# A change to a kernel

A Trainium2 kernel in raw Bass. Each change is traced through the code before it is run; then its result is given, and at the end why.

## The inputs

From the reference program:

~~~python
D_MODEL = 1024
BATCH = 1
SEQ = 256
DEPTH = 2
CHUNK = 64
EPS = 1e-6
N_BRANCHES = 2
D_CONV = D_MODEL
CONV_KERNEL = 31
D_POOL = D_MODEL
POOL_WINDOWS = (2, 4, 8, 16)
N_POOL_GROUPS = len(POOL_WINDOWS)
POOL_GROUP = D_POOL // N_POOL_GROUPS
D_IN = 2 * D_CONV + D_POOL + N_BRANCHES * D_MODEL
N_MOD = 6
PEER_HEADS = 8
PEER_NKEYS = 128
PEER_EXPERTS = PEER_NKEYS * PEER_NKEYS
PEER_DKEY = 256
PEER_DHALF = PEER_DKEY // 2
PEER_TOPK = 16
PEER_BLOCK = 128
kernel_name = "hybrid_gated_conv_pool_peer_encoder"
_drawn_inputs = setup_inputs
def setup_inputs(seed: int = 0) -> dict:
    key = jax.random.key(seed)
    ks = jax.random.split(key, 24)
    f32 = jnp.float32
    L, D = DEPTH, D_MODEL
    nrm = lambda k, shape, s: jax.random.normal(k, shape, f32) * s
    return {
        "x": nrm(ks[0], (BATCH, SEQ, D), 1.0),
        "c": nrm(ks[1], (BATCH, D), 1.0),
        "ada_w": nrm(ks[2], (L, D, N_MOD * D), 0.5 * D ** -0.5),
        "ada_b": nrm(ks[3], (L, N_MOD * D), 0.02),
        "norm1_g": 1.0 + nrm(ks[4], (L, D), 0.05),
        "w_in": nrm(ks[5], (L, D, D_IN), D ** -0.5),
        "b_in": nrm(ks[6], (L, D_IN), 0.02),
        "conv_w": nrm(ks[7], (L, CONV_KERNEL, D_CONV), CONV_KERNEL ** -0.5),
        "conv_b": nrm(ks[8], (L, D_CONV), 0.02),
        "conv_ln_g": 1.0 + nrm(ks[9], (L, D_CONV), 0.05),
        "conv_ln_b": nrm(ks[10], (L, D_CONV), 0.02),
        "w_conv_out": nrm(ks[11], (L, D_CONV, D), D_CONV ** -0.5),
        "pool_w": nrm(ks[12], (L, N_POOL_GROUPS, POOL_GROUP, POOL_GROUP), POOL_GROUP ** -0.5),
        "pool_scale": 0.5 + nrm(ks[13], (L, D_POOL), 0.1),
        "w_out": nrm(ks[14], (L, D, D), D ** -0.5),
        "b_out": nrm(ks[15], (L, D), 0.02),
        "norm2_g": 1.0 + nrm(ks[16], (L, D), 0.05),
        "peer_wq": nrm(ks[17], (L, D, PEER_HEADS * PEER_DKEY), D ** -0.5),
        "peer_keys": nrm(ks[18], (L, PEER_HEADS, 2, PEER_NKEYS, PEER_DHALF), PEER_DHALF ** -0.5),
        "peer_u": nrm(ks[19], (L, PEER_EXPERTS, D), D ** -0.5),
        "peer_v": nrm(ks[20], (L, PEER_EXPERTS, D), 1.0),
        "final_g": 1.0 + nrm(ks[21], (D,), 0.05),
    }
def setup_inputs(seed=0):
    import zlib
    import numpy as np
    out = dict(_drawn_inputs(seed))
    spreads = {}
    factors = {'b_in': 3.423, 'conv_b': 2.781, 'conv_ln_b': 3.377}
    for name, (base, spread) in spreads.items():
        noise = np.random.default_rng([zlib.crc32(name.encode()), seed]).standard_normal(out[name].shape)
        drawn = base * np.exp(spread * noise) if base else spread * noise
        out[name] = __import__('jax').numpy.asarray(drawn.astype(out[name].dtype))
    for name, factor in factors.items():
        out[name] = (out[name] * factor).astype(out[name].dtype)
    return out
~~~

## The kernel

This version passes the check below. Parts that the changes do not touch are left out, as marked.

~~~python
import numpy as np
import concourse.bass as bass
from concourse import mybir
from concourse.alu_op_type import AluOpType as ALU
from contextlib import ExitStack
F32 = mybir.dt.float32
F32R = mybir.dt.float32r
U32 = mybir.dt.uint32
ACT = mybir.ActivationFunctionType
AX = mybir.AxisListType
P = 128
D = 1024
T = 256
DEPTH = 2
KD = D // P
KP = 3
KV = KD - KP
TT = T // P
TAPS = 31
PADC = TAPS - 1
WINDOWS = (2, 4, 8, 16)
PADP = 16
HEADS = 8
HP = 2 * HEADS
NKEYS = 128
TOPK = 16
CHUNKS = NKEYS
EPS = 1e-6
NEG = -3.0e38
SLOTS = 4
SLOT = 2048
SEC = 1024
NB = SEC // SLOTS
CPS = 2
CSEC = SLOTS * CPS
USECS = CHUNKS // CSEC
N_ADA, N_IN = 6, 5
S_ADA01 = 0
S_X = 2
S_CO = 10
S_OUT = 11
S_Y = 12
S_Q1 = 14
S_U = 15
S_V = S_U + USECS
N_SEC = S_V + USECS
W_IN, W_CO, W_OUT, W_Q, N_W = 0, 16, 24, 32, 48
X_SECTIONS = ((("in", 0), ("in", 1), ("ada", 8), ("ada", 9)),
# ... lines 49 to 55 left out
Y_SECTIONS = ((("ada", 20), ("ada", 21), ("q", 0), ("q", 1)),
              (("q", 2), ("q", 3), ("ada", 22), ("ada", 23)))
Y_PLACE = {block: (S_Y + i, s) for i, slots in enumerate(Y_SECTIONS) for s, block in enumerate(slots)}
X_PLACE = {block: (S_X + i, s) for i, slots in enumerate(X_SECTIONS) for s, block in enumerate(slots)}
def place(n):
    if n < W_CO:
        return X_PLACE["in", n // 2]
    if n < W_Q:
        return (S_CO if n < W_OUT else S_OUT), n % 8 // 2
    if n < W_Q + KD:
        return Y_PLACE["q", (n - W_Q) // 2]
    return S_Q1, n % 8 // 2
V_N1, V_BIN, V_CB, V_LG, V_LB, V_PS, V_BO, V_N2 = 0, 8, 48, 56, 64, 72, 80, 88
ROWS_A = 96
V_ADAB, V_C, V_FG = ROWS_A, ROWS_A + 48, ROWS_A + 56
ROWS_B = 64
NVEC = ROWS_A + ROWS_B
M_SH1, M_SC1, M_G1, M_SH2, M_SC2, M_G2 = (KD * i for i in range(6))
TG = 4
NTG = T // TG
TB = 8
TV = 2
def build(nc, x, c, ada_w, ada_b, norm1_g, w_in, b_in, conv_w, conv_b, conv_ln_g, conv_ln_b, w_conv_out,
          pool_w, pool_scale, w_out, b_out, norm2_g, peer_wq, peer_keys, peer_u, peer_v, final_g, out):
    ctx = ExitStack()
    with ctx:
        def sb(name, shape, dt=F32, stack=ctx):
            return stack.enter_context(nc.sbuf_tensor(name, shape, dt))
        def sem(name):
            return ctx.enter_context(nc.semaphore(name))
        ring = sb("ring", [P, SLOTS, SLOT])
        x_t = sb("x_t", [P, KD, T])
        ident = sb("ident", [P, P])
        mean_w = sb("mean_w", [P, P])
        iota = sb("iota", [P, P])
        vecs = sb("vecs", [P, DEPTH * NVEC])
        lv = sb("lv", [P, NVEC])
        st_hi = sb("st_hi", [P, 2, D], F32R)
        st_lo = sb("st_lo", [P, 2, D], F32R)
        c_act = sb("c_act", [P, KD])
        mod = sb("mod", [P, 6 * KD])
# ... lines 97 to 99 left out
        eps = sb("eps", [P, 1])
        ones = sb("ones", [P, 1])
        own = sb("own", [P, 2, TB * TG])
        ps = ctx.enter_context(nc.psum_tensor("ps", [P, 8, 512], F32))
        def tile(j):
            return ps[:, j % 4, 0:T]
        def co_tile(j):
            return ps[:, 4 + j % 2, 0:T]
        def pair(j):
            return ps[:, j // 2, (j % 2) * T:(j % 2 + 1) * T]
        def weight_tile(s, j):
            return ring[:, s, :].rearrange("p (k n) -> p k n", k=KD)[:, :, (j % 2) * P:(j % 2 + 1) * P]
        def by_group(v):
            return v.rearrange("p (k n) -> p k n", k=KD)
# ... lines 114 to 116 left out
        h = sb("h", [P, KD, T], stack=mix)
        sq = sb("sq", [P, KD, T], stack=mix)
        scaled = sb("scaled", [P, KD, T], stack=mix)
        u_pad = sb("u_pad", [P, KD, PADC + T], stack=mix)
        conv = sb("conv", [P, KD, T], stack=mix)
        p_pad = sb("p_pad", [P, KD, PADP + T], stack=mix)
        y_parts = ExitStack()
        y_hi = sb("y_hi", [P, KD, T], F32R, stack=y_parts)
        y_lo = sb("y_lo", [P, KD, T], F32R, stack=y_parts)
        y_parts.close()
        win_a = sb("win_a", [P, KD, PADP + T], stack=mix)
        win_b = sb("win_b", [P, KD, PADP + T], stack=mix)
        gate_a, gate_b, q_t = gates_q[:, 0:KD, :], gates_q[:, KD:2 * KD, :], gates_q
        pool_out = sb("pool_out", [P, KD, T], stack=mix)
        val_y = sb("val_y", [P, KD, T], stack=mix)
        keys_n = scaled[:, :, :].rearrange("p k (a n) -> p (k a) n", a=2)
        xn = val_y
        tap_p = scaled[:, 0:2 * KP, :].rearrange("p (b k) t -> p b k t", b=2)
        ada_acc = [v.rearrange("p k t -> p (k t)")[:, at:at + SEC] for v, at in (
            (pool_out, 0), (pool_out, SEC), (pool_out, 0), (pool_out, SEC), (val_y, 0), (u_pad, 0))]
        pw = sb("pw", [P, KD, 2 * P], stack=mix)
        cw_n = sb("cw_n", [124, 2, P], stack=mix)
        cw = sb("cw", [P, 2 * 124], stack=mix)
        root = sb("root", [P, T], stack=mix)
        rs = sb("rs", [P, T], stack=mix)
        rows = sb("rows", [P, 2 * DEPTH, P], stack=mix)
        mix.close()
        gs = sb("gs", [P, CHUNKS * T])
        idx_t = sb("idx_t", [P, 3, T])
        part = ExitStack()
# ... lines 147 to 154 left out
        R0 = 96 * T
        def tail(at, n, dt=F32):
            v = gs[:, R0 + at:R0 + at + n]
            return v if dt is F32 else v.bitcast(dt)
# ... lines 159 to 179 left out
        ring_full = [sem(f"ring_full{s}") for s in range(SLOTS)]
# ... lines 181 to 184 left out
        out_done = sem("out_done")
        consts_ready = sem("consts_ready")
        start_mm = sem("start_mm")
        vecs_ready = sem("vecs_ready")
        c_ready = sem("c_ready")
        x_ready = sem("x_ready")
        setup_mm = sem("setup_mm")
        setup_ready = sem("setup_ready")
        rs_ready = sem("rs_ready")
        xn_ready = sem("xn_ready")
        h_hi_ready = sem("h_hi_ready")
        ada_part = sem("ada_part")
        ada_mm = sem("ada_mm")
        w_hi = sem("w_hi")
        w_lo = sem("w_lo")
        part_mm = sem("part_mm")
        glu_ready = sem("glu_ready")
        tap_ready = sem("tap_ready")
        tap_added = sem("tap_added")
        sqc_ready = sem("sqc_ready")
        sq2_ready = sem("sq2_ready")
        sum_ready = sem("sum_ready")
        x_hi_ready = sem("x_hi_ready")
        y_out = sem("y_out")
        mod_ready = sem("mod_ready")
        sq_ready = sem("sq_ready")
        mean_mm = sem("mean_mm")
        root_ready = sem("root_ready")
        scaled_ready = sem("scaled_ready")
        h_ready = sem("h_ready")
# ... lines 215 to 254 left out
        def kview(w):
            return w.rearrange("l (k p) n -> l p k n", p=P)
# ... lines 257 to 260 left out
        pw_v = pool_w.rearrange("l g (k p) d -> l p (g k) d", p=P)
        def slot_done(eng, s, l, section, i=0):
            eng.wait_ge(slot_read[s], (l * N_SEC + i) + (section + 2))
        passed = sem("passed")
        def wait_alone(eng, semaphore, value):
            eng.wait_ge(semaphore, value)
            eng.sem_inc(passed, 1)
        block = ctx.enter_context(nc.Block())
        @block.sync
        def _(sp):
            sp.dma_start(val_y[:, :, :].rearrange("p (a k) t -> p a (k t)", a=TT),
                         x[0].rearrange("(a p) d -> p a d", p=P)).then_inc(x_in, 16)
            def load(l, first, i, s, dst, src):
                sp.wait_ge(slot_read[s], (l * N_SEC + i) + (first + 1))
                sp.dma_start(dst, src).then_inc(ring_full[s], 16)
            def stream(l, first, count, source):
                with sp.Fori(0, count) as i:
                    for s in range(SLOTS):
                        load(l, first, i, s, *source(i, s))
            def columns(l, w):
                return lambda i, s: (ring[:, s, :].rearrange("p (k n) -> p k n", k=KD),
                                     w[l, :, :, bass.ds(i * SEC + s * NB, NB)])
            def experts(l, w):
                return lambda i, s: (ring[:, s, :].rearrange("p (c d) -> p c d", c=CPS),
                                     w[l, :, bass.ds(i * CSEC + s * CPS, CPS), :])
            with sp.Fori(0, DEPTH) as l:
                def plain(first, w, section):
                    for s in range(SLOTS):
                        load(l, first, 0, s, *columns(l, w)(section, s))
# ... lines 290 to 309 left out
        def _(pool):
# ... lines 311 to 321 left out
            with pool.Fori(0, DEPTH) as l:
# ... lines 323 to 328 left out
                for tap in range(1, TAPS):
                    pool.wait_ge(tap_ready, l * TAPS + (tap + 1))
                    pool.tensor_tensor(conv[:, KV:KD, :], conv[:, KV:KD, :], tap_p[:, tap % 2, :, :],
                                       ALU.add).then_inc(tap_added, 1)
                    pool.drain()
                wait_alone(pool, z_out, l * (N_IN * KD) + (4 + 3 * KD))
                pool.drain()
                def window(dst, src, g, lo, shift):
                    k = 2 * g
                    end = PADP + T
                    pool.tensor_tensor(dst[:, k:KD, lo:end], src[:, k:KD, lo:end],
                                       src[:, k:KD, lo - shift:end - shift], ALU.add)
                    pool.drain()
# ... lines 342 to 364 left out
                def away_rows(i, n):
                    pool.wait_ge(hot2_ready, (l * NTG + i * TB) + (n + 1))
                    pool.tensor_tensor(
                        away[:, n % 2, :, :], iota[:, :].unsqueeze(1).broadcast_to([P, TG, P]),
                        idx_t[:, 2, bass.ds(i * (TB * TG) + n * TG, TG)].unsqueeze(2).broadcast_to([P, TG, P]),
                        ALU.subtract).then_inc(away_ready, 1)
                def weight_turn(i, last=False):
                    for n in range(TB):
                        if not (last and n == TB - 1):
                            away_rows(i, n + 1)
                        pool.wait_ge(hot1_eq, (l * NTG + i * TB) + (n + 1))
                        pool.tensor_tensor(
                            hot1[:, n % 2, TV:TG, :], hot1[:, n % 2, TV:TG, :],
                            idx_t[:, 1, bass.ds(i * (TB * TG) + n * TG + TV, TG - TV)].unsqueeze(2).broadcast_to(
                                [P, TG - TV, P]), ALU.mult).then_inc(hot1_weighted, 1)
# ... lines 380 to 384 left out
        def _(act):
            for l in range(DEPTH):
                at = 0
                for w, n in ((norm1_g, 8), (b_in, 40), (conv_b, 8), (conv_ln_g, 8), (conv_ln_b, 8),
                             (pool_scale, 8), (b_out, 8), (norm2_g, 8)):
                    act.dma_start(rows[at:at + n, 2 * l, :], w[l].rearrange("(r p) -> r p", p=P)).then_inc(rows_in, 16)
                    at += n
                act.dma_start(rows[0:48, 2 * l + 1, :], ada_b[l].rearrange("(r p) -> r p", p=P)).then_inc(rows_in, 16)
                act.dma_start(rows[48:56, 2 * l + 1, :], c[0].rearrange("(r p) -> r p", p=P)).then_inc(rows_in, 16)
                act.dma_start(rows[56:64, 2 * l + 1, :], final_g.rearrange("(r p) -> r p", p=P)).then_inc(rows_in, 16)
            act.sem_inc(z_out, 4)
            act.sem_inc(hot2_ready, 2)
            act.sem_inc(s_act, 2)
            act.sem_inc(ut_hi, 2)
            act.wait_ge(vecs_ready, 1)
            act.activation(c_act[:, :], vecs[:, V_C:V_C + KD], ACT.Silu).then_inc(c_ready, 1)
            def norm_root(l, n, per):
                act.activation(sq[:, :, :], x_t[:, :, :], ACT.Square).then_inc(sq_ready, 1)
                act.wait_ge(mean_mm, l * per + n)
                act.activation(root[:, :], ps[:, 6, 0:T], ACT.Sqrt, bias=eps[:, 0:1]).then_inc(root_ready, 1)
            def tap_product(l, tap):
                if tap == 0:
                    act.wait_ge(glu_ready, l * KD + KD)
                for k in range(KV, KD if tap < TAPS else KV):
                    w, u = cw[:, tap * KD + k:tap * KD + k + 1], u_pad[:, k, tap:tap + T]
                    if tap == 0:
                        last = act.activation(conv[:, k, :], u, ACT.Identity, bias=lv[:, V_CB + k:V_CB + k + 1], scale=w)
                    else:
                        if k == KV and tap > 2:
                            act.wait_ge(tap_added, l * (TAPS - 1) + (tap - 2))
                        last = act.activation(tap_p[:, tap % 2, k - KV, :], u, ACT.Copy, scale=w)
                    if k == KD - 1:
                        last.then_inc(tap_ready, 1)
            def square(l, j):
                act.wait_ge(x_sum, l * KD + (j + 1))
                act.activation(sq[:, j, :], x_t[:, j, :], ACT.Square).then_inc(sq2_ready, 1)
            def round_w(l, n):
                section, s = place(n)
                if n % 2 == 0:
                    act.wait_ge(ring_full[s], l * (N_SEC * 16) + (section + 1) * 16)
                act.wait_ge(part_mm, l * N_W + (n + 1))
                act.activation(by_group(st_hi[:, n % 2, :]), weight_tile(s, n), ACT.Copy).then_inc(w_hi, 1)
            with act.Fori(0, DEPTH) as l:
                act.wait_ge(x_ready, l + 1)
                for i in range(2):
                    act.dma_start(cw_n[:, i, :], cw_v[l, 124 * i:124 * i + 124, :]).then_inc(small_in, 16)
                for i in range(2):
                    act.dma_start(keys_n[:, KD * i:KD * (i + 1), :],
                                  keys_v[l, :, KD * i:KD * (i + 1), :]).then_inc(small_in, 16)
                act.dma_start(pw[:, :, :], pw_v[l]).then_inc(small_in, 16)
                norm_root(l, 1, 3)
                round_w(l, 0)
                round_w(l, 1)
                act.wait_ge(mod_ready, l * 3 + 1)
                act.wait_ge(xn_ready, l + 1)
                for k in range(KD):
                    act.activation(h_hi[:, k, :], xn[:, k, :], ACT.Identity, bias=mod[:, M_SH1 + k:M_SH1 + k + 1],
                                   scale=amp[:, 0, k:k + 1]).then_inc(h_hi_ready, 1)
                act.wait_ge(h_ready, l * KD + KD)
                for i, (dst, func) in enumerate(((val_y, ACT.Identity), (sq, ACT.Sigmoid), (p_pad, ACT.Identity),
                                                 (gate_a, ACT.Sigmoid), (gate_b, ACT.Sigmoid))):
                    for j in range(KD):
                        n = i * KD + j
# ... lines 448 to 455 left out
                        act.activation(o, tile(j), func,
                                       bias=lv[:, V_BIN + n:V_BIN + n + 1]).then_inc(z_out, 1)
                        if n >= W_CO:
                            for tap in (2 * (n - W_CO), 2 * (n - W_CO) + 1):
                                tap_product(l, tap)
                for k in range(KD):
                    act.wait_ge(cen_ready, l * KD + (k + 1))
                    act.activation(sq[:, k, :], conv[:, k, :], ACT.Square).then_inc(sqc_ready, 1)
                round_w(l, W_CO)
                act.wait_ge(mean_mm, l * 3 + 2)
                act.activation(root[:, :], ps[:, 6, 0:T], ACT.Sqrt, bias=eps[:, 0:1]).then_inc(root_ready, 1)
                for k in range(KD):
                    act.wait_ge(scaled_ready, l * (2 * KD) + (k + 1))
                    act.activation(conv[:, k, :], scaled[:, k, :], ACT.Silu, bias=lv[:, V_LB + k:V_LB + k + 1],
                                   scale=lv[:, V_LG + k:V_LG + k + 1]).then_inc(conv_act, 1)
                for n in range(W_CO + 1, W_OUT + 1):
                    round_w(l, n)
                act.wait_ge(mod_ready, l * 3 + 2)
                for j in range(KD):
# ... lines 475 to 477 left out
                    act.activation(scaled[:, j, :], tile(j), ACT.Identity, bias=g1b[:, j:j + 1],
                                   scale=mod[:, M_G1 + j:M_G1 + j + 1]).then_inc(res_ready, 1)
                    if j:
                        square(l, j - 1)
                square(l, KD - 1)
                round_w(l, W_Q)
                round_w(l, W_Q + 1)
                act.wait_ge(mean_mm, l * 3 + 3)
                act.activation(root[:, :], ps[:, 6, 0:T], ACT.Sqrt, bias=eps[:, 0:1]).then_inc(root_ready, 1)
                for k in range(KD):
                    act.wait_ge(scaled_ready, l * (2 * KD) + (KD + k + 1))
                    act.activation(h_hi[:, k, :], scaled[:, k, :], ACT.Identity,
                                   bias=mod[:, M_SH2 + k:M_SH2 + k + 1]).then_inc(h_hi_ready, 1)
                for j in range(HP):
                    if 0 < j < HP - 1:
                        round_w(l, W_Q + j + 1)
                    act.wait_ge(part_mm, l * N_W + (W_Q + j + 3))
                    act.activation(q_t[:, j, :], tile(j), ACT.Copy).then_inc(q_out, 1)
                act.wait_ge(score_mm, l * TT + 2)
                act.activation(scores[:, HP * P:2 * HP * P].rearrange("p (b n) -> p b n", n=512),
                               ps[:, 4:8, :], ACT.Copy).then_inc(score_a, 1)
                def round_u(sec, n):
                    sec, n = sec + n // CSEC, n % CSEC
                    cc, b = sec * CSEC + n, n % 2
                    if b == 0:
                        act.wait_ge(ut_mm, (l * (CHUNKS // 2) + sec * (CSEC // 2)) + (n // 2 + 1))
                    else:
                        slot_done(act, n // CPS, l, S_U, sec)
                    act.wait_ge(s_mm, (l * CHUNKS + cc) + 1)
                    act.activation(st_hi[:, b, :].rearrange("p (a n) -> p a n", a=2),
                                   ps[:, 2 * b:2 * b + 2, :], ACT.Copy).then_inc(ut_hi, 1)
                def gelu(cc, b):
                    act.wait_ge(s_mm, (l * CHUNKS + cc) + 3)
                    act.activation(gs[:, bass.ds(cc * T, T)], ps[:, 4 + b, 0:T], ACT.Gelu).then_inc(s_act, 1)
                def u_section(i, last=False):
                    for n in range(CSEC):
                        if not (last and n == CSEC - 1):
                            round_u(i, n + 1)
                        gelu(i * CSEC + n, n % 2)
# ... lines 517 to 524 left out
                with act.Fori(0, NTG // TB) as i:
                    for n in range(TB):
# ... lines 527 to 530 left out
                        act.wait_ge(w_mm, (l * NTG + i * TB) + (n + 1))
                        act.activation(hot2[:, b, :, :], away[:, b, :, :], ACT.Relu, bias=1.0,
                                       scale=-1.0).then_inc(hot2_ready, 1)
                act.wait_ge(w_used, l * NTG + (NTG + 2))
                with act.Fori(0, USECS) as i:
                    for n in range(CSEC):
                        b = n % 2
                        if n % CPS == 0:
                            act.wait_ge(ring_full[n // CPS], (l * N_SEC + i) * 16 + (S_V + 1) * 16)
                        act.wait_ge(pv_mm, (l * CHUNKS + i * CSEC) + (n + 1))
                        act.activation(st_hi[:, b, :], ring[:, n // CPS, b * D:(b + 1) * D], ACT.Copy)
                        act.activation(p_hi[:, b, :], gs[:, bass.ds(i * (CSEC * T) + n * T, T)],
                                       ACT.Copy).then_inc(v_hi_ready, 1)
                act.wait_ge(pv_mm, l * CHUNKS + (CHUNKS + 2))
                act.activation(o_sb[:, 0, :].rearrange("p (a n) -> p a n", a=2), ps[:, 0:2, :], ACT.Copy).then_inc(o_a, 1)
            act.wait_ge(x_ready, DEPTH + 1)
            norm_root(0, 3 * DEPTH + 1, 0)
            act.wait_ge(o_mm, DEPTH + 1)
            act.activation(o_sb[:, 0, :].rearrange("p (a n) -> p a n", a=2), ps[:, 0:2, :], ACT.Copy).then_inc(fin_ready, 1)
        @block.vector
        def _(dve):
            dve.sem_inc(ut_lo, 2)
            dve.sem_inc(w_used, 2)
            dve.wait_ge(start_mm, 1)
            for l in range(DEPTH):
                dve.tensor_copy(vecs[:, l * NVEC:l * NVEC + ROWS_A], ps[:, 2 * l, 0:ROWS_A])
                last = dve.tensor_copy(vecs[:, l * NVEC + ROWS_A:(l + 1) * NVEC], ps[:, 2 * l + 1, 0:ROWS_B])
            last.then_inc(vecs_ready, 1)
            dve.wait_ge(start_mm, 2)
            dve.tensor_copy(x_t[:, :, :].rearrange("p (b c) t -> p b (c t)", c=2), ps[:, 4:8, :]).then_inc(x_ready, 1)
            def norm_scale(l, n, gain):
                dve.wait_ge(root_ready, n)
                dve.reciprocal(rs[:, :], root[:, :])
                dve.drain()
                for k in range(KD):
                    dve.scalar_tensor_tensor(scaled[:, k, :], x_t[:, k, :], gain(k), rs[:, :], ALU.mult,
                                             ALU.mult).then_inc(scaled_ready, 1)
            wait_alone(dve, c_ready, 1)
            with dve.Fori(0, DEPTH) as l:
                dve.wait_ge(x_ready, l + 1)
                dve.tensor_copy(lv[:, :], vecs[:, bass.ds(l * NVEC, NVEC)])
                dve.memset(u_pad[:, :, 0:PADC], 0.0)
                def ada_steps(section, s, dst, ks=range(KD)):
                    o = dst.rearrange("p (s n) -> p s n", s=2)
                    for k in ks:
                        w = ring[:, s:s + 2, k * NB:(k + 1) * NB]
                        if k == 0:
                            dve.wait_ge(ring_full[s], l * (N_SEC * 16) + (section + 1) * 16)
                            dve.wait_ge(ring_full[s + 1], l * (N_SEC * 16) + (section + 1) * 16)
                            last = dve.tensor_scalar(o, w, c_act[:, 0:1], None, ALU.mult)
                        else:
                            dve.drain()
                            last = dve.scalar_tensor_tensor(o, w, c_act[:, k:k + 1], o, ALU.mult, ALU.add)
                        if k == KD - 1:
                            last.then_inc(slot_read[s], 1)
                            dve.drain().then_inc(slot_read[s + 1], 1)
                            dve.drain().then_inc(ada_part, 1)
                def ada_half(a, q):
                    acc = ada_acc[a]
                    return acc[:, q * 2 * NB:(q + 1) * 2 * NB]
                def ada_between(n, at, section, s, dst):
                    if at <= n < at + 4:
                        ada_steps(section, s, dst, (2 * (n - at), 2 * (n - at) + 1))
                def rest_w(n):
                    section, s = place(n)
                    dve.wait_ge(w_hi, l * N_W + (n + 1))
                    dve.tensor_tensor(by_group(st_lo[:, n % 2, :]), weight_tile(s, n),
                                      by_group(st_hi[:, n % 2, :]).bitcast(F32),
                                      ALU.subtract).then_inc(slot_read[s] if n % 2 else w_lo, 1)
                def take_mod(a0, a1):
                    dve.wait_ge(ada_mm, l * (2 * N_ADA) + 2 * a1)
                    dve.tensor_tensor(mod[:, a0 * KD:a1 * KD], ps[:, 7, a0 * KD:a1 * KD],
                                      lv[:, V_ADAB + a0 * KD:V_ADAB + a1 * KD], ALU.add)
                    dve.drain()
                ada_steps(S_ADA01, 0, ada_half(0, 0))
                ada_steps(S_ADA01, 2, ada_half(0, 1))
                ada_steps(S_ADA01 + 1, 0, ada_half(1, 0))
                dve.wait_ge(root_ready, l * 3 + 1)
                dve.reciprocal(rs[:, :], root[:, :]).then_inc(rs_ready, 1)
                ada_steps(S_ADA01 + 1, 2, ada_half(1, 1))
                dve.wait_ge(setup_mm, l + 1)
                dve.tensor_copy(cw[:, :], ps[:, 4, 0:2 * 124])
                dve.tensor_copy(keys_t[:, :, :].rearrange("p (b c) n -> p b (c n)", c=4), ps[:, 0:4, :]).then_inc(setup_ready, 1)
                take_mod(0, 2)
                dve.scalar_tensor_tensor(amp[:, 0, :], mod[:, M_SC1:M_SC1 + KD], 1.0, lv[:, V_N1:V_N1 + KD], ALU.add,
                                         ALU.mult).then_inc(mod_ready, 1)
                dve.drain()
                rest_w(0)
                dve.wait_ge(xn_ready, l + 1)
                for k in range(KD):
                    dve.tensor_scalar(h[:, k, :], xn[:, k, :], amp[:, 0, k:k + 1],
                                      mod[:, M_SH1 + k:M_SH1 + k + 1], ALU.mult, ALU.add).then_inc(h_ready, 1)
                dve.drain()
                for k in range(KD):
                    dve.wait_ge(h_hi_ready, l * (2 * KD) + (k + 1))
                    last = dve.tensor_tensor(h_lo[:, k, :], h[:, k, :], h_hi[:, k, :].bitcast(F32), ALU.subtract)
                last.then_inc(x_lo_ready, 1)
                for n in range(W_CO):
                    if n:
                        rest_w(n)
                    ada_between(n, 1, *X_PLACE["ada", 8], ada_half(2, 0))
                    ada_between(n, 9, *X_PLACE["ada", 10], ada_half(2, 1))
                for j in range(KD):
                    dve.wait_ge(z_out, l * (N_IN * KD) + (4 + KD + j + 1))
                    dve.tensor_tensor(u_pad[:, j, PADC:PADC + T], val_y[:, j, :], sq[:, j, :], ALU.mult).then_inc(glu_ready, 1)
                dve.drain()
                for k in range(KV):
# ... lines 638 to 649 left out
                for k in range(KV):
                    dve.scalar_tensor_tensor(conv[:, k, :], u_pad[:, k, TAPS - 1:TAPS - 1 + T],
                                             cw[:, (TAPS - 1) * KD + k:(TAPS - 1) * KD + k + 1], conv[:, k, :],
                                             ALU.mult, ALU.add).then_inc(conv_ready, 1)
                ada_steps(*X_PLACE["ada", 18], ada_half(4, 1), (3, 4))
                dve.wait_ge(cen_mm, l + 1)
                for k in range(KD):
                    dve.tensor_tensor(conv[:, k, :], conv[:, k, :], ps[:, 5, 0:T], ALU.subtract).then_inc(cen_ready, 1)
                ada_steps(*X_PLACE["ada", 18], ada_half(4, 1), (5, 6, 7))
                dve.wait_ge(root_ready, l * 3 + 2)
                dve.reciprocal(rs[:, :], root[:, :])
                dve.drain()
# ... lines 662 to 690 left out
                dve.scalar_tensor_tensor(amp[:, 1, :], mod[:, M_SC2:M_SC2 + KD], 1.0, lv[:, V_N2:V_N2 + KD],
                                         ALU.add, ALU.mult).then_inc(mod_ready, 1)
                for j in range(KD):
                    if j + 1 < KD:
                        rest_w(W_OUT + j + 1)
                    dve.wait_ge(res_ready, l * KD + (j + 1))
                    dve.tensor_tensor(x_t[:, j, :], x_t[:, j, :], scaled[:, j, :], ALU.add).then_inc(x_sum, 1)
                ada_steps(*Y_PLACE["ada", 20], ada_half(5, 0))
                rest_w(W_Q)
# ... lines 700 to 714 left out
                def rest_u(cc, b):
                    dve.wait_ge(ut_hi, (l * CHUNKS + cc) + 3)
                    dve.tensor_tensor(st_lo[:, b, :].rearrange("p (a n) -> p a n", a=2), ps[:, 2 * b:2 * b + 2, :],
                                      st_hi[:, b, :].bitcast(F32).rearrange("p (a n) -> p a n", a=2),
                                      ALU.subtract).then_inc(ut_lo, 1)
                def top8(values, at):
                    dve.max(best_v[:, at:at + 8], values)
                    dve.drain()
                    dve.max_index(best_i[:, at:at + 8], best_v[:, at:at + 8], values)
                def without(values, spare):
                    dve.match_replace(out=spare, in_to_replace=best_v[:, 0:8], in_values=values, imm_value=NEG)
                    dve.drain()
# ... lines 727 to 800 left out
                def own_rows(first, n):
                    dve.drain()
                    dve.tensor_copy(own[:, :, 0:n], idx_t[:, 0:2, bass.ds(first, n)])
                    dve.drain()
                def hot_rows(n):
                    dve.tensor_tensor(
                        hot1[:, n % 2, TV:TG, :], iota[:, :].unsqueeze(1).broadcast_to([P, TG - TV, P]),
                        own[:, 0, n * TG + TV:(n + 1) * TG].unsqueeze(2).broadcast_to([P, TG - TV, P]),
                        ALU.is_equal).then_inc(hot1_eq, 1)
                    for k in range(TV):
                        t = n * TG + k
                        last = dve.tensor_scalar(hot1[:, n % 2, k, :], iota[:, :], own[:, 0, t:t + 1],
                                                 own[:, 1, t:t + 1], ALU.is_equal, ALU.mult)
                    last.then_inc(hot1_ready, 1)
                def weigh(g, b):
                    dve.wait_ge(w_mm, (l * NTG + g) + 3)
                    acts = gs[:, :].rearrange("p (c t) -> p t c", t=T)[:, bass.ds(g * TG, TG), :]
                    dve.tensor_tensor(acts, acts, ps[:, b, :].rearrange("p (t c) -> p t c", t=TG),
                                      ALU.mult).then_inc(w_used, 1)
# ... lines 820 to 851 left out
            norm_scale(0, 3 * DEPTH + 1, lambda k: vecs[:, V_FG + k:V_FG + k + 1])
            dve.wait_ge(o_mm, DEPTH + 1)
            dve.tensor_copy(o_sb[:, 1, :].rearrange("p (a n) -> p a n", a=2), ps[:, 2:4, :]).then_inc(fin_ready, 1)
        @block.tensor
        def _(pe):
# ... lines 857 to 862 left out
            pe.wait_ge(consts_ready, 1)
            pe.wait_ge(rows_in, 16 * 11 * DEPTH)
            for l in range(DEPTH):
                pe.transpose(ps[:, 2 * l, 0:ROWS_A], rows[0:ROWS_A, 2 * l, :], ident[0:ROWS_A, 0:ROWS_A])
# ... lines 867 to 870 left out
            def to_channels(src):
                for k in range(KD):
                    for a in range(TT):
                        last = pe.transpose(ps[:, 4 + k // 2, (k % 2) * T + a * P:(k % 2) * T + (a + 1) * P],
                                            src[:, a, k * P:(k + 1) * P], ident[:, :])
                return last
            to_channels(xin).then_inc(start_mm, 1)
            pe.wait_ge(c_ready, 1)
            def mean_of(src, bank, before=lambda k: None, first=0):
                for k in range(KD):
                    before(k)
                    last = pe.matmul(ps[:, bank, 0:T], mean_w[:, :], src[:, (first + k) % KD, :], start=(k == 0),
                                     stop=(k == KD - 1))
                return last
            def ada_sum(l, a, halves=(0, 1)):
                acc = ada_acc[a]
                for q in halves:
                    pe.wait_ge(ada_part, l * (2 * N_ADA) + (2 * a + q + 1))
                    for j in range(q * KD // 2, (q + 1) * KD // 2):
                        last = pe.matmul(ps[:, 7, a * KD + j:a * KD + j + 1], acc[:, j * P:(j + 1) * P], ones[:, 0:1],
                                         start=True, stop=True)
                    last.then_inc(ada_mm, 1)
            def split_tile(l, n, before=None, x_hi=h_hi, x_lo=h_lo, out=None, hi_ready=None, between=lambda: None):
                b, (section, s) = n % 2, place(n)
                out = tile(n) if out is None else out
                pe.wait_ge(w_hi, l * N_W + (n + 1))
                if before:
                    before()
                for k in range(KD):
                    if n in (0, W_CO, W_OUT, W_Q):
                        hi_ready(k)
                    pe.matmul(out, st_hi[:, b, k * P:(k + 1) * P], x_hi[:, k, :], start=(k == 0), stop=False)
                if b:
                    slot_done(pe, s, l, section)
                else:
                    pe.wait_ge(w_lo, l * (N_W // 2) + (n // 2 + 1))
                for k in range(KD):
                    pe.matmul(out, st_lo[:, b, k * P:(k + 1) * P], x_hi[:, k, :], start=False, stop=False)
                between()
                pe.wait_ge(x_lo_ready, l * 4 + (1 if n < W_CO else 2 if n < W_OUT else 3 if n < W_Q else 4))
                for k in range(KD):
                    last = pe.matmul(out, st_hi[:, b, k * P:(k + 1) * P], x_lo[:, k, :], start=False,
                                     stop=(k == KD - 1))
                last.then_inc(part_mm, 1)
            with pe.Fori(0, DEPTH) as l:
                pe.wait_ge(sq_ready, l + 1)
                mean_of(sq, 6).then_inc(mean_mm, 1)
                pe.wait_ge(small_in, l * (5 * 16) + 5 * 16)
                for j in range(HP):
                    pe.transpose(ps[:, j // 4, (j % 4) * P:(j % 4 + 1) * P], keys_n[:, j, :], ident[:, :])
                for i in range(2):
                    last = pe.transpose(ps[:, 4, i * 124:(i + 1) * 124], cw_n[:, i, :], ident[0:124, 0:124])
                last.then_inc(setup_mm, 1)
                ada_sum(l, 0)
                ada_sum(l, 1)
                pe.wait_ge(setup_ready, l + 1)
                for n in range(W_CO):
                    split_tile(l, n, lambda: pe.wait_ge(z_out, l * (N_IN * KD) + (n + 1)),
                               hi_ready=lambda k: pe.wait_ge(h_hi_ready, l * (2 * KD) + (k + 1)))
                ada_sum(l, 2)
                pe.wait_ge(h_ready, l * KD + KD)
                for n in range(W_CO, N_IN * KD):
                    section, s = X_PLACE["in", n // 2]
                    if n % 2 == 0:
                        pe.wait_ge(ring_full[s], l * (N_SEC * 16) + (section + 1) * 16)
                    pe.wait_ge(z_out, l * (N_IN * KD) + (n + 1))
                    for k in range(KD):
                        at = k * NB + n % 2 * P
                        last = pe.matmul(tile(n), ring[:, s, at:at + P], h[:, k, :], start=(k == 0), stop=(k == KD - 1))
                    if n % 2:
                        last.then_inc(slot_read[s], 1)
# ... lines 942 to 944 left out
                mean_of(conv, 5, lambda k: k < KP or pe.wait_ge(conv_ready, l * KV + (k - KP + 1)), KV).then_inc(cen_mm, 1)
                mean_of(sq, 6, lambda k: pe.wait_ge(sqc_ready, l * KD + (k + 1))).then_inc(mean_mm, 1)
                pe.wait_ge(pooled_ready, l + 1)
                pe.wait_ge(z_out, l * (N_IN * KD) + (N_IN * KD + 4))
# ... lines 949 to 957 left out
                def bank_of(sem_, n, banks):
                    return (lambda: pe.wait_ge(sem_, l * KD + (n % KD - banks + 1))) if n % KD >= banks else None
                for n in range(W_CO, W_OUT):
                    split_tile(l, n, bank_of(y_out, n, 2), out=co_tile(n), between=lambda: n == W_CO and ada_sum(l, 4, (1,)),
# ... lines 962 to 966 left out
                pe.wait_ge(sum_ready, l + 1)
                pe.matmul(ps[:, 6, 0:T], mean_w[:, :], sq[:, 0, :], start=True, stop=True).then_inc(mean_mm, 1)
                for n in range(HP):
                    split_tile(l, W_Q + n, (lambda: pe.wait_ge(q_out, l * HP + (n - 3))) if n >= 4 else None,
                               hi_ready=lambda k: pe.wait_ge(h_hi_ready, l * (2 * KD) + (KD + k + 1)))
                pe.wait_ge(mod_ready, l * 3 + 2)
# ... lines 973 to 981 left out
                def turn_u(sec, n):
                    sec, n = sec + n // CSEC, n % CSEC
                    cc, b, s = sec * CSEC + n, n % 2, n // CPS
                    if n % CPS == 0:
                        pe.wait_ge(ring_full[s], (l * N_SEC + sec) * 16 + (S_U + 1) * 16)
                    pe.wait_ge(ut_hi, (l * CHUNKS + cc) + 1)
                    pe.wait_ge(ut_lo, (l * CHUNKS + cc) + 1)
                    for k in range(KD):
                        last = pe.transpose(ps[:, 2 * b + k // 4, (k % 4) * P:(k % 4 + 1) * P],
                                            ring[:, s, b * D + k * P:b * D + (k + 1) * P], ident[:, :])
                    last.then_inc(slot_read[s] if b == CPS - 1 else ut_mm, 1)
                def use_u(sec, n):
                    cc, b = sec * CSEC + n, n % 2
                    o = ps[:, 4 + b, 0:T]
                    pe.wait_ge(s_act, (l * CHUNKS + cc) + 1)
                    pe.wait_ge(ut_hi, (l * CHUNKS + cc) + 3)
                    for k in range(KD):
                        pe.matmul(o, st_hi[:, b, k * P:(k + 1) * P], h_hi[:, k, :], start=(k == 0), stop=False)
                        pe.matmul(o, st_hi[:, b, k * P:(k + 1) * P], h_lo[:, k, :], start=False, stop=False)
                    pe.wait_ge(ut_lo, (l * CHUNKS + cc) + 3)
                    for k in range(KD):
                        last = pe.matmul(o, st_lo[:, b, k * P:(k + 1) * P], h_hi[:, k, :], start=False, stop=(k == KD - 1))
                    last.then_inc(s_mm, 1)
                def u_section(i, last=False):
                    for n in range(CSEC):
                        if not (last and n == CSEC - 1):
                            turn_u(i, n + 1)
                        use_u(i, n)
# ... lines 1010 to 1031 left out
                pe.wait_ge(w_used, l * NTG + (NTG + 2))
                def v_section(i, first=False, final=False):
                    for n in range(CSEC):
                        b = n % 2
# ... lines 1036 to 1056 left out
                to_channels(o_sb).then_inc(o_mm, 1)
            pe.wait_ge(sq_ready, DEPTH + 1)
            mean_of(sq, 6).then_inc(mean_mm, 1)
            for k in range(KD):
                pe.wait_ge(scaled_ready, DEPTH * 2 * KD + k + 1)
                for a in range(TT):
                    last = pe.transpose(ps[:, 2 * a + k // 4, (k % 4) * P:(k % 4 + 1) * P],
                                        scaled[:, k, a * P:(a + 1) * P], ident[:, :])
            last.then_inc(o_mm, 1)
_INS = ["x", "c", "ada_w", "ada_b", "norm1_g", "w_in", "b_in", "conv_w", "conv_b", "conv_ln_g", "conv_ln_b",
        "w_conv_out", "pool_w", "pool_scale", "w_out", "b_out", "norm2_g", "peer_wq", "peer_keys", "peer_u",
        "peer_v", "final_g"]
def kernel(**inputs):
# ... lines 1070 to 1073 left out
    for name in _INS:
        a = np.ascontiguousarray(inputs[name])
        arrays[f"in_{name}"] = a
        args.append(nc.dram_tensor(f"in_{name}", a.shape, mybir.dt.from_np(a.dtype), kind="ExternalInput").ap())
    args.append(nc.dram_tensor("out_x", (1, T, D), F32, kind="ExternalOutput").ap())
# ... lines 1079 to 1082 left out
~~~

## The check

Each version is built for the chip and then run in the instruction-level simulator with its race detector on. The run must end, and the outputs must be finite and agree with the reference within bounds. A version can fail by a data race, a semaphore race, a deadlock, NaN or inf, wrong values, a read of memory that it has not written, or a refusal by the build. The simulator fills memory that was never written with NaN and refuses most reads of bytes that still belong to an earlier tile.

## Change 1, to the kernel above

~~~diff
--- before.py
+++ after.py
@@ -71,6 +71,7 @@
 ROWS_B = 64
 NVEC = ROWS_A + ROWS_B
 M_SH1, M_SC1, M_G1, M_SH2, M_SC2, M_G2 = (KD * i for i in range(6))
+KA = 3
 TG = 4
 NTG = T // TG
 TB = 8
@@ -131,6 +132,8 @@
         val_y = sb("val_y", [P, KD, T], stack=mix)
         keys_n = scaled[:, :, :].rearrange("p k (a n) -> p (k a) n", a=2)
         xn = val_y
+        ada_prod = [w[:, :, :].rearrange("p k t -> p (k t)")[:, 0:KA * 2 * NB].rearrange("p (k s n) -> p k s n", k=KA, s=2)
+                    for w in (win_a, win_b)]
         tap_p = scaled[:, 0:2 * KP, :].rearrange("p (b k) t -> p b k t", b=2)
         ada_acc = [v.rearrange("p k t -> p (k t)")[:, at:at + SEC] for v, at in (
             (pool_out, 0), (pool_out, SEC), (pool_out, 0), (pool_out, SEC), (val_y, 0), (u_pad, 0))]
@@ -194,6 +197,7 @@
         xn_ready = sem("xn_ready")
         h_hi_ready = sem("h_hi_ready")
         ada_part = sem("ada_part")
+        ada_prod_ready = sem("ada_prod_ready")
         ada_mm = sem("ada_mm")
         w_hi = sem("w_hi")
         w_lo = sem("w_lo")
@@ -398,10 +402,6 @@
             act.sem_inc(ut_hi, 2)
             act.wait_ge(vecs_ready, 1)
             act.activation(c_act[:, :], vecs[:, V_C:V_C + KD], ACT.Silu).then_inc(c_ready, 1)
-            def norm_root(l, n, per):
-                act.activation(sq[:, :, :], x_t[:, :, :], ACT.Square).then_inc(sq_ready, 1)
-                act.wait_ge(mean_mm, l * per + n)
-                act.activation(root[:, :], ps[:, 6, 0:T], ACT.Sqrt, bias=eps[:, 0:1]).then_inc(root_ready, 1)
             def tap_product(l, tap):
                 if tap == 0:
                     act.wait_ge(glu_ready, l * KD + KD)
@@ -424,15 +424,31 @@
                     act.wait_ge(ring_full[s], l * (N_SEC * 16) + (section + 1) * 16)
                 act.wait_ge(part_mm, l * N_W + (n + 1))
                 act.activation(by_group(st_hi[:, n % 2, :]), weight_tile(s, n), ACT.Copy).then_inc(w_hi, 1)
+            def ada_products(l, a, q):
+                h, s = 2 * a + q, 2 * q
+                for slot in (s, s + 1):
+                    act.wait_ge(ring_full[slot], l * (N_SEC * 16) + (S_ADA01 + a + 1) * 16)
+                if h >= 2:
+                    act.wait_ge(ada_mm, l * (2 * N_ADA) + (h - 1))
+                for k in range(KD - KA, KD):
+                    last = act.activation(ada_prod[h % 2][:, k - KD + KA, :, :], ring[:, s:s + 2, k * NB:(k + 1) * NB],
+                                          ACT.Copy, scale=c_act[:, k:k + 1])
+                last.then_inc(ada_prod_ready, 1)
             with act.Fori(0, DEPTH) as l:
                 act.wait_ge(x_ready, l + 1)
+                ada_products(l, 0, 0)
                 for i in range(2):
                     act.dma_start(cw_n[:, i, :], cw_v[l, 124 * i:124 * i + 124, :]).then_inc(small_in, 16)
                 for i in range(2):
                     act.dma_start(keys_n[:, KD * i:KD * (i + 1), :],
                                   keys_v[l, :, KD * i:KD * (i + 1), :]).then_inc(small_in, 16)
                 act.dma_start(pw[:, :, :], pw_v[l]).then_inc(small_in, 16)
-                norm_root(l, 1, 3)
+                act.activation(sq[:, :, :], x_t[:, :, :], ACT.Square).then_inc(sq_ready, 1)
+                ada_products(l, 0, 1)
+                act.wait_ge(mean_mm, l * 3 + 1)
+                act.activation(root[:, :], ps[:, 6, 0:T], ACT.Sqrt, bias=eps[:, 0:1]).then_inc(root_ready, 1)
+                ada_products(l, 1, 0)
+                ada_products(l, 1, 1)
                 round_w(l, 0)
                 round_w(l, 1)
                 act.wait_ge(mod_ready, l * 3 + 1)
@@ -544,7 +560,9 @@
                 act.wait_ge(pv_mm, l * CHUNKS + (CHUNKS + 2))
                 act.activation(o_sb[:, 0, :].rearrange("p (a n) -> p a n", a=2), ps[:, 0:2, :], ACT.Copy).then_inc(o_a, 1)
             act.wait_ge(x_ready, DEPTH + 1)
-            norm_root(0, 3 * DEPTH + 1, 0)
+            act.activation(sq[:, :, :], x_t[:, :, :], ACT.Square).then_inc(sq_ready, 1)
+            act.wait_ge(mean_mm, 3 * DEPTH + 1)
+            act.activation(root[:, :], ps[:, 6, 0:T], ACT.Sqrt, bias=eps[:, 0:1]).then_inc(root_ready, 1)
             act.wait_ge(o_mm, DEPTH + 1)
             act.activation(o_sb[:, 0, :].rearrange("p (a n) -> p a n", a=2), ps[:, 0:2, :], ACT.Copy).then_inc(fin_ready, 1)
         @block.vector
@@ -570,7 +588,7 @@
                 dve.wait_ge(x_ready, l + 1)
                 dve.tensor_copy(lv[:, :], vecs[:, bass.ds(l * NVEC, NVEC)])
                 dve.memset(u_pad[:, :, 0:PADC], 0.0)
-                def ada_steps(section, s, dst, ks=range(KD)):
+                def ada_steps(section, s, dst, ks=range(KD), shared=None):
                     o = dst.rearrange("p (s n) -> p s n", s=2)
                     for k in ks:
                         w = ring[:, s:s + 2, k * NB:(k + 1) * NB]
@@ -581,7 +599,10 @@
                         else:
                             dve.drain()
                             last = dve.scalar_tensor_tensor(o, w, c_act[:, k:k + 1], o, ALU.mult, ALU.add)
-                        if k == KD - 1:
+                        if k == (KD - 1 if shared is None else KD - KA - 1):
+                            if shared is not None:
+                                dve.wait_ge(ada_prod_ready, l * 4 + shared)
+                                last = dve.drain()
                             last.then_inc(slot_read[s], 1)
                             dve.drain().then_inc(slot_read[s + 1], 1)
                             dve.drain().then_inc(ada_part, 1)
@@ -602,12 +623,12 @@
                     dve.tensor_tensor(mod[:, a0 * KD:a1 * KD], ps[:, 7, a0 * KD:a1 * KD],
                                       lv[:, V_ADAB + a0 * KD:V_ADAB + a1 * KD], ALU.add)
                     dve.drain()
-                ada_steps(S_ADA01, 0, ada_half(0, 0))
-                ada_steps(S_ADA01, 2, ada_half(0, 1))
-                ada_steps(S_ADA01 + 1, 0, ada_half(1, 0))
+                ada_steps(S_ADA01, 0, ada_half(0, 0), range(KD - KA), shared=1)
+                ada_steps(S_ADA01, 2, ada_half(0, 1), range(KD - KA), shared=2)
+                ada_steps(S_ADA01 + 1, 0, ada_half(1, 0), range(KD - KA), shared=3)
                 dve.wait_ge(root_ready, l * 3 + 1)
                 dve.reciprocal(rs[:, :], root[:, :]).then_inc(rs_ready, 1)
-                ada_steps(S_ADA01 + 1, 2, ada_half(1, 1))
+                ada_steps(S_ADA01 + 1, 2, ada_half(1, 1), range(KD - KA), shared=4)
                 dve.wait_ge(setup_mm, l + 1)
                 dve.tensor_copy(cw[:, :], ps[:, 4, 0:2 * 124])
                 dve.tensor_copy(keys_t[:, :, :].rearrange("p (b c) n -> p b (c n)", c=4), ps[:, 0:4, :]).then_inc(setup_ready, 1)
@@ -885,10 +906,17 @@
             def ada_sum(l, a, halves=(0, 1)):
                 acc = ada_acc[a]
                 for q in halves:
+                    if a < 2:
+                        pe.wait_ge(ada_prod_ready, l * 4 + (2 * a + q + 1))
+                        prod = ada_prod[q].rearrange("p k s n -> p k (s n)")
+                        for j in range(KD // 2):
+                            for k in range(KA):
+                                pe.matmul(ps[:, 7, a * KD + q * KD // 2 + j:a * KD + q * KD // 2 + j + 1],
+                                          prod[:, k, j * P:(j + 1) * P], ones[:, 0:1], start=(k == 0), stop=False)
                     pe.wait_ge(ada_part, l * (2 * N_ADA) + (2 * a + q + 1))
                     for j in range(q * KD // 2, (q + 1) * KD // 2):
                         last = pe.matmul(ps[:, 7, a * KD + j:a * KD + j + 1], acc[:, j * P:(j + 1) * P], ones[:, 0:1],
-                                         start=True, stop=True)
+                                         start=(a >= 2), stop=True)
                     last.then_inc(ada_mm, 1)
             def split_tile(l, n, before=None, x_hi=h_hi, x_lo=h_lo, out=None, hi_ready=None, between=lambda: None):
                 b, (section, s) = n % 2, place(n)
@@ -913,6 +941,7 @@
                                      stop=(k == KD - 1))
                 last.then_inc(part_mm, 1)
             with pe.Fori(0, DEPTH) as l:
+                ada_sum(l, 0, (0,))
                 pe.wait_ge(sq_ready, l + 1)
                 mean_of(sq, 6).then_inc(mean_mm, 1)
                 pe.wait_ge(small_in, l * (5 * 16) + 5 * 16)
@@ -921,7 +950,7 @@
                 for i in range(2):
                     last = pe.transpose(ps[:, 4, i * 124:(i + 1) * 124], cw_n[:, i, :], ident[0:124, 0:124])
                 last.then_inc(setup_mm, 1)
-                ada_sum(l, 0)
+                ada_sum(l, 0, (1,))
                 ada_sum(l, 1)
                 pe.wait_ge(setup_ready, l + 1)
                 for n in range(W_CO):
~~~

### Trace

1. The diff, in order.
- `KA = 3`: a new constant.
- `ada_prod`: two views, of win_a and win_b, shape [P, 3, 2, 256].
- `ada_prod_ready`: a new semaphore.
- `norm_root` is removed and written out at both call sites.
- `ada_products(l, a, q)` on act: reads ring and c_act, writes ada_prod, waits ring_full and ada_mm.
- Act's loop head: four calls of it, around the Square and the Sqrt.
- `ada_steps` gains `shared`; with it, dve does k = 0..4 and waits ada_prod_ready.
- `ada_sum` gains product matmuls into bank 7, and `start=(a >= 2)` on the old ones.
- PE: `ada_sum(l, 0, (0,))` moves ahead of the sq_ready wait, and half 1 stays after setup.

2. Do the views fit? win_a holds 8 * 272 = 2176 floats per partition, and `0:KA * 2 * NB` is 1536. The split into k=3, s=2, n=256 is exact. An activation writing [P, 2, 256] from `ring[:, s:s + 2, k * NB:(k + 1) * NB]` has matching shapes in SBUF, and the scale is a [P, 1] operand, which an ACTIVATE takes. Fits.

3. Who else holds win_a and win_b? They lie over y_hi/y_lo, and over gs after `mix.close()`. For l = 1, act starts after `act.wait_ge(x_ready, l + 1)`; that follows `to_channels(o_sb)`, which comes after the PV work of layer 0. Within a layer the pool's window sums come after `wait_alone(pool, z_out, l * (N_IN * KD) + (4 + 3 * KD))`. Those z_out counts need in-projection tiles, which PE issues after `ada_sum(l, 1)`. The waits named order this reuse; pool lines 323 to 328 are left out.

4. Semaphore counts. Act raises ada_prod_ready once per call, four per layer. Dve waits l*4 + 1..4 and PE waits l*4 + (2a+q+1), giving 1, 2, 3, 4 at l = 0 and 5..8 at l = 1. ada_mm rises 12 per layer. h = 2 overwrites ada_prod[0] after ada_mm ≥ 1 (half (0,0)), h = 3 overwrites ada_prod[1] after 2. At l = 1 these are 13 and 14. Each names the right reader.

5. Can the ring be refilled under act? Dve at k = 4 waits `ada_prod_ready, l * 4 + shared`, then drains, then raises slot_read[s] and slot_read[s + 1]. Act's last product carries the increment, and ScalarE is strict FIFO, so its earlier reads came before. The third drain raises ada_part after the k = 4 sum has landed. Refill is guarded.

6. Is there a cycle? Act's (0,0) needs x_ready and section 0. PE's first half needs that and dve's part. Act then does Square and (0,1), and waits mean_mm; PE reaches mean_of after half (0,0). Act's (1,0) needs section 1 in slots 0 and 1, released by dve's shared=1, and ada_mm 1. Act's (1,1) needs ada_mm 2, which PE raises after small_in; those DMAs were issued by act before its Square. Dve's root_ready wait is met before that. No cycle.

7. Does the moved `ada_sum(l, 0, (0,))` write bank 7 while dve still copies `ps[:, 4:8, :]` into x_t? PE first waits ada_prod_ready; act raised it only after x_ready, which that copy increments. Ordered through act.

8. New read of c_act on act. Act wrote it by `act.activation(c_act[:, :], ..., ACT.Silu).then_inc(c_ready, 1)` and now reads it as `scale=c_act[:, k:k + 1]`. What lies between at l = 0? Waits on x_ready and ring_full. x_ready 1 comes from dve after start_mm 2, and PE raised that before `pe.wait_ge(c_ready, 1)`. Dve's own c_ready wait comes after x_ready. So no printed line orders the Silu's write with act's read. The Trainium skill, on VectorE, warns that program order is not enough here: a ScalarE accumulator output used as the next op's scale was read stale. FIFO issue does not close it. In time, x_ready should fall well after the Silu, so values would probably be right; whether the detector reports it on one queue is not shown. This stays an open race.

9. Bank 7 accumulation, half (0,0). Columns are 0..3. For j = 0: k=0 with `start=(k == 0)`, then k=1, 2 with start False, so column 0 holds the product sum. For j = 1, the k=0 matmul has start True again. The Trainium skill's PSUM page says first_mm clears the written-bits of the whole 2 KiB bank over the quadrants written, leaving data in place. `ps[:, 7, ...]` is one bank, and the output covers all 128 partitions, so column 0's bit is cleared. j = 2 clears columns 0 and 1; j = 3 clears 0, 1, 2. After the loop only column 3 has its bit set.

10. Then the acc matmuls run with `start=(a >= 2)`, False for a = 0. Column 0: bit clear, so it overwrites; the three products are lost. Columns 1 and 2: likewise. Column 3: bit set, adds correctly. Could the loop order save it? No: all four j finish their products before the first acc matmul. Half (0,1) does the same to columns 4..7, keeping only 7; a = 1 keeps only 11 and 15. Columns finished earlier lose bits only, not data, so they keep their values.

11. Size of the error. Twelve of the sixteen columns for shift 1 and scale 1 lack k = 5, 6, 7, three eighths of the contraction. With ada_w at 0.5 * D**-0.5 and silu(c) of rms near 0.6, a mod entry has spread near 0.3 and the missing part near 0.18. That goes straight into `amp` and the shift of h, in both layers, for three quarters of the channels. All numbers stay finite.

12. The rest. The old acc matmuls for a ≥ 2 keep start True, one matmul per column, so nothing accumulates there. The final Square and Sqrt keep `3 * DEPTH + 1`, as `0 * 0 + n` gave. No wait was dropped with norm_root.

13. Weighing. By the PSUM page's bit rule the products are lost on every schedule, since PE runs matmuls in order. The c_act read is a possible race that the detector might name earlier; its report on one engine's own queue is less sure. Expected: a run that ends finite, with shift and scale of the first norm wrong.

Verdict before the run: it gives wrong values (chance of passing: 4 in 100).

### Result

The version failed with a data race.

~~~text
RaceCondition: Single-core race (core 0)
READ(c_act) without proper synchronization with prior op WRITE(c_act) which is Activation instruction #23, but this READ is only synchronized with Activation instructions through #0.
Prior Instruction I-1050 : ACT Activation wait:S[vecs_ready]>=1 out=[dt.float32@c_act_set:[[8, 128], [1, 8]]] in=[dt.float32@vecs_set+144:[[320, 128], [1, 8]], 0, 1, 0] func=ActivationFunctionType.Silu  update:S[c_ready]++1
Current Instruction I-1065 : ACT Activation wait:S[ring_full1]>=R[Activation_tmp_1061] out=[dt.float32@win_a_set:[[2176, 128], [1, 512]]] in=[dt.float32@ring_set+1280:[[8192, 128], [2048, 2], [1, 256]], 0, dt.float32@c_act_set+5:[[8, 128], [1, 1]], 0] func=ActivationFunctionType.Copy 
~~~

## Trying a fix

Step 8 found this: I-1050 is the Silu raising c_ready, and I-1065, which waits on ring_full1 and scales by c_act+5, is the first product of `ada_products(l, 0, 0)`. Act must wait on c_ready. Steps 9 and 10 name a second fault, also mended: each column's accumulation must close before the next start.

~~~diff
--- before.py
+++ after.py
@@ -435,4 +435,5 @@
                                           ACT.Copy, scale=c_act[:, k:k + 1])
                 last.then_inc(ada_prod_ready, 1)
+            wait_alone(act, c_ready, 1)
             with act.Fori(0, DEPTH) as l:
                 act.wait_ge(x_ready, l + 1)
@@ -910,10 +911,10 @@
                         pe.wait_ge(ada_prod_ready, l * 4 + (2 * a + q + 1))
                         prod = ada_prod[q].rearrange("p k s n -> p k (s n)")
-                        for j in range(KD // 2):
-                            for k in range(KA):
-                                pe.matmul(ps[:, 7, a * KD + q * KD // 2 + j:a * KD + q * KD // 2 + j + 1],
-                                          prod[:, k, j * P:(j + 1) * P], ones[:, 0:1], start=(k == 0), stop=False)
                     pe.wait_ge(ada_part, l * (2 * N_ADA) + (2 * a + q + 1))
                     for j in range(q * KD // 2, (q + 1) * KD // 2):
+                        at = (j - q * KD // 2) * P
+                        for k in range(KA if a < 2 else 0):
+                            pe.matmul(ps[:, 7, a * KD + j:a * KD + j + 1], prod[:, k, at:at + P], ones[:, 0:1],
+                                      start=(k == 0), stop=False)
                         last = pe.matmul(ps[:, 7, a * KD + j:a * KD + j + 1], acc[:, j * P:(j + 1) * P], ones[:, 0:1],
                                          start=(a >= 2), stop=True)
~~~

The wait on c_ready stands before act's loop, so every product follows the finished Silu. Each of columns 0 to 15 of bank 7 now takes three products and the partial sum in succession; a later start clears only bits of finished columns. The counts of ada_prod_ready, ada_part and ada_mm stay as they were, and the Silu needs nothing from later act code, so no cycle arises. The remaining risk is an overlap of win_a or win_b in left-out lines. Chance of passing: 85 in 100.

The patched version passed the check.

The pass confirms both mends together; neither hunk was tested alone, and the patched version was not run on a chip. It cures both faults, but gives up product matmuls ahead of the ada_part wait. "Act must wait on c_ready" is too strong: a drain after the Silu would also order the pair. For bank 7, by the written-bits rule alone, the old order of the products would keep the sums too with `start=True` on only the first matmul of the half, since then no start falls while a column is open.

## Why change 1 failed

The rule comes from the message: order on the ACT queue is not taken as completion. Before the change, the printed reader of `c_act` was dve, behind `wait_alone(dve, c_ready, 1)`. For bank 7, the skill's PSUM page gives the rule: a start clears the bank's written-bits, so a column still open is overwritten by its next matmul. One matmul per column with `start=True` had kept that harmless.

On a chip, the Trainium skill's VectorE page reports a ScalarE accumulator output read stale as the next op's scale. Here ring and x_ready waits lie between, so harm is possible in principle but not shown; not run.

The trace in hindsight. Step 8 found the very pair, showed that x_ready does not cover it, and left it as "an open race". Step 13 then ranked it below the lost products, since "its report on one engine's own queue is less sure". That was the false turn. The order is missing on every schedule, and act reads `c_act` before PE's first product matmul can start, since PE waits for ada_prod_ready. The printed code hints at the rule: dve and pool put `drain()` between dependent operations on their own queues.

Steps 9 and 10 describe a second fault, which follows from the PSUM page's zero region. The first run stopped before the outputs were compared, and the patched version no longer has the fault, so no run showed the wrong values or the size that step 11 estimates.

Step 5 holds as far as the check goes: the patched version keeps dve's plain ada_prod_ready wait before the refill, and it passed with the race detector on.

To carry over. When a change makes an engine read, even as a per-partition scale, what that same engine wrote earlier, look between the two for a drain, or a wait that rests, directly or through another engine, on an increment raised by the writer or by a later compute instruction on its queue, and where there is none expect a race report, ahead of faults that only appear in the output.
